# A change to a kernel

A Trainium2 kernel in Tile. Each change is traced through the code before it is run; then its result is given, and at the end why.

## The inputs

From the reference program:

~~~python
D_MODEL = 1024
BATCH = 1
SEQ = 256
DEPTH = 1
CHUNK = 64
N_MEM = 256
N_BRANCH = 4
MIX_W = D_MODEL // 2
CONV_WIDTH = 31
GLA_H = 4
GLA_DK = MIX_W // (2 * GLA_H)
GLA_DV = MIX_W // GLA_H
GLA_LOWRANK = 16
GLA_TAU = 16.0
SB_DH = 64
SB_H = MIX_W // SB_DH
SB_BLOCK = 128
LRU_BLOCKS = 8
LRU_BW = MIX_W // LRU_BLOCKS
LRU_CONV = 4
LRU_C = 8.0
MEM_H = 4
MEM_DH = D_MODEL // MEM_H
N_EXPERTS = 32
TOP_K = 4
MOE_FF = D_MODEL
SWIGLU_LIMIT = 7.0
SWIGLU_ALPHA = 1.702
MOE_BLOCK = 128
LN_EPS = 1e-5
DEEPNORM_ALPHA = (2 * DEPTH) ** 0.25
DEEPNORM_BETA = (8 * DEPTH) ** -0.25
IN_SIZES = (MIX_W, MIX_W,
            GLA_H * GLA_DK, GLA_H * GLA_DK, GLA_H * GLA_DV, GLA_H * GLA_DV, GLA_LOWRANK,
            SB_H * SB_DH, SB_H * SB_DH, SB_H * SB_DH,
            MIX_W, MIX_W,
            N_BRANCH * D_MODEL)
IN_COLS = sum(IN_SIZES)
SPLIT_POINTS = tuple(int(v) for v in np.cumsum(IN_SIZES)[:-1])
kernel_name = "hybrid_streaming_encoder_deepnorm_moe"
~~~

The reference program's inputs, by name, type and shape:

~~~text
x: float32 [1, 256, 1024]
mem: float32 [1, 256, 1024]
ln0_g: float32 [1024]
ln0_b: float32 [1024]
w_in: float32 [1, 1024, 9232]
b_in: float32 [1, 9232]
conv_a_w: float32 [1, 31, 512]
conv_a_b: float32 [1, 512]
ln_a_g: float32 [1, 512]
ln_a_b: float32 [1, 512]
gla_wa2: float32 [1, 16, 256]
gla_ba: float32 [1, 256]
gla_norm_g: float32 [1, 128]
conv_d_w: float32 [1, 4, 512]
conv_d_b: float32 [1, 512]
lru_wa: float32 [1, 8, 64, 64]
lru_ba: float32 [1, 512]
lru_wx: float32 [1, 8, 64, 64]
lru_bx: float32 [1, 512]
lru_lambda: float32 [1, 512]
w_branch: float32 [1, 4, 512, 1024]
w_out: float32 [1, 1024, 1024]
b_out: float32 [1, 1024]
ln1_g: float32 [1, 1024]
ln1_b: float32 [1, 1024]
ca_wq: float32 [1, 1024, 1024]
ca_wk: float32 [1, 1024, 1024]
ca_wv: float32 [1, 1024, 1024]
ca_wo: float32 [1, 1024, 1024]
ln2_g: float32 [1, 1024]
ln2_b: float32 [1, 1024]
router_w: float32 [1, 1024, 32]
router_b: float32 [1, 32]
moe_w1: float32 [1, 32, 1024, 2048]
moe_b1: float32 [1, 32, 2048]
moe_w2: float32 [1, 32, 1024, 1024]
moe_b2: float32 [1, 32, 1024]
ln3_g: float32 [1, 1024]
ln3_b: float32 [1, 1024]
~~~

## The kernel

This version passes the check below. Parts that the changes do not touch are left out, as marked.

~~~python
from contextlib import ExitStack
import concourse.bass as bass
import concourse.tile as tile
from concourse import mybir
from concourse._compat import with_exitstack
F32 = mybir.dt.float32
F32R = mybir.dt.float32r
BF16 = mybir.dt.bfloat16
I32 = mybir.dt.int32
AF = mybir.ActivationFunctionType
ALU = mybir.AluOpType
AX = mybir.AxisListType
ET = mybir.EngineType
PSUM = bass.MemoryType.PSUM
P = 128
D = 1024
T = 256
NT = 2
KD = 8
NE = 32
# ... lines 21 to 27 left out
ALPHA = 2.0 ** 0.25
# ... lines 29 to 34 left out
for _name, _w in (("b0", 20), ("b1", 52), ("blr", 1), ("ln0g", 8), ("ln0b", 8), ("caw", 124), ("cab", 4),
# ... lines 36 to 41 left out
def hybrid_layer_kernel(ctx: ExitStack, tc: tile.TileContext, t, dbg=None):
    nc = tc.nc
    V, A, G, PE, S = nc.vector, nc.scalar, nc.gpsimd, nc.tensor, nc.sync
    ctx.enter_context(tc.manual_schedule())
    def dump(name, ap):
        if dbg and name in dbg:
            S.dma_start(dbg[name], ap)
    xrow = t["x"].rearrange("b (n p) d -> p (b n) d", p=P)
    cp = ctx.enter_context(tc.tile_pool(name="consts", bufs=1))
    slots = {}
    def open_ring(names, **kw):
        pool = ctx.enter_context(tc.tile_pool(name="ring_" + names[0], bufs=1, reuse_waits="tile", **kw))
        slots.update((n, pool) for n in names)
    def slot(where, shape, name, dt=F32):
        return slots[where].tile(shape, dt, tag=where, name=name)
    def hi_lo(where, name, n=2 * D):
        w = slot(where, [P, 2, n], name, F32R)
        return w[:, 0, :], w[:, 1, :]
    def by_k(pair):
        return tuple(a.rearrange("p (k t) -> p k t", k=KD) for a in pair)
    open_ring(["m", "raw0", "raw1", "W0", "W1", "W2"])
    pre = ctx.enter_context(ExitStack())
    pmm = pre.enter_context(tc.tile_pool(name="pmm", bufs=2, space=PSUM, reuse_waits="tile"))
    pax = pre.enter_context(tc.tile_pool(name="pax", bufs=2, space=PSUM, reuse_waits="tile"))
    pzs = ExitStack()
    pz = pzs.enter_context(tc.tile_pool(name="pz", bufs=4, space=PSUM, side="right", reuse_waits="tile"))
# ... lines 68 to 77 stand in the diff
        return cols[:rows, o:o + 1]
    def bias_col(c):
        return col("b0", c // P) if c < 2560 else col("b1", (c - 2576) // P)
    ident = cp.tile([P, P], F32, name="ident")
    G.memset(ident, 0.0)
    G.affine_select(out=ident, in_=ident, compare_op=ALU.not_equal, fill=1.0, base=0, pattern=[[-1, P]],
                    channel_multiplier=1)
    eps = cp.tile([P, 1], F32, name="eps")
    G.memset(eps, EPS)
    def aggr(pool, st, tag):
        mv = pool.tile([P, 2], F32, tag=tag + "mv", name=tag + "mv", bufs=2)
        V.bn_aggr(mv, st)
        rstd = pool.tile([P, 1], F32, tag=tag + "rs", name=tag + "rs", bufs=2)
        A.activation(rstd, mv[:, 1:2], AF.Sqrt, bias=eps)
        return mv[:, 0:1], rstd
    def norm(x, mean, rstd):
        V.reciprocal(rstd, rstd)
        V.tensor_scalar(x, x, mean, rstd, ALU.subtract, ALU.mult)
    def split(src, hi, lo):
        A.copy(hi, src)
        V.tensor_tensor(lo, src, hi.bitcast(F32), ALU.subtract)
    def mm3(out, wa, xa, ks, first=True, last=True):
        (wh, wl), (xh, xl) = wa, xa
        for i in ks:
            PE.matmul(out, wh(i), xh(i), start=first and i == ks[0], stop=False)
        for i in ks:
            PE.matmul(out, wh(i), xl(i), start=False, stop=False)
        for i in ks:
            PE.matmul(out, wl(i), xh(i), start=False, stop=last and i == ks[-1])
    class Unit:
        def __init__(self, src, k, c, run):
            self.src, self.k, self.c, self.run = src, k, c, run
            self.i = len(queue)
        def load(self):
            where = "m" if self.i == 2 else f"raw{(self.i - (self.i > 2)) % 2}"
            self.raw = slot(where, [P, self.k * self.c], "w_f")
            S.dma_start(self.raw, self.src)
        def split(self):
            hi, lo = hi_lo(f"W{self.i % 3}", "w_hl")
            n = self.k * self.c * POOL_PART // 16
# ... lines 118 to 124 stand in the diff
                G.tensor_tensor(lo[:, :n], self.raw[:, :n], hi.bitcast(F32)[:, :n], ALU.subtract)
            if n < self.k * self.c:
                V.tensor_tensor(lo[:, n:], self.raw[:, n:], hi.bitcast(F32)[:, n:], ALU.subtract)
            self.w = tuple(a.rearrange("p (k c) -> p k c", k=self.k) for a in (hi, lo))
    queue = []
    chains, conv, heavy = [], [None], []
    def advance():
        for c in sorted(chains, key=lambda c: c is conv[0]):
            if c is conv[0] and heavy:
                heavy.pop()
                continue
            try:
                next(c)
            except StopIteration:
                chains.remove(c)
    def finish(c):
        while c in chains:
            advance()
    st_ = {"load": 0, "split": 0, "done": 0}
    def prime(nl, ns):
        while st_["load"] < min(nl, len(queue)):
            queue[st_["load"]].load()
            st_["load"] += 1
        while st_["split"] < min(ns, len(queue)):
            queue[st_["split"]].split()
            st_["split"] += 1
    def step(n=1):
        for _ in range(n):
            i = st_["done"]
            prime(i + 3, i + 2)
            advance()
            prime(i + 4, i + 3)
            r = queue[i].run(queue[i].w)
            next(r)
            advance()
            for _ in r:
                pass
            st_["done"] += 1
    def cm(ps, j, w, x, k, off=0):
        sl = slice(off + j * P, off + (j + 1) * P)
        mm3(ps[:, j, :], (lambda i: w[0][:, i, sl], lambda i: w[1][:, i, sl]),
            (lambda i: x[0][:, i, :], lambda i: x[1][:, i, :]), range(k))
    def tm(ps, n, w, x, k):
        sl = slice(n * P, (n + 1) * P)
        mm3(ps[:, n, :], (lambda i: x[0][:, i, sl], lambda i: x[1][:, i, sl]),
            (lambda i: w[0][:, i, :], lambda i: w[1][:, i, :]), range(k))
    pms, pmi = [(pz, "z")], [0]
    def psum():
        pool, tag = pms[pmi[0] % len(pms)]
        pmi[0] += 1
        return pool.tile([P, 2, T], F32, tag=tag, name="ps_mm")
    def to_cm(xn, n, dst, g, b, alloc=None):
        for q in range(2):
            ps = alloc() if alloc else pax.tile([P, 4, P], F32, tag="ax", name="ps_tr")
            for j in range(4):
                k = 4 * q + j
                PE.transpose(ps[:, j, :], xn[:, k * P:(k + 1) * P], ident)
            for j in range(4):
                k = 4 * q + j
                o = dst[:, k, n * P:(n + 1) * P]
                if q:
                    V.tensor_scalar(o, ps[:, j, :], col(g, k), col(b, k), ALU.mult, ALU.add)
                else:
                    A.activation(o, ps[:, j, :], AF.Identity, bias=col(b, k), scale=col(g, k))
# ... lines 189 to 192 left out
    def unit_in(q, f, token_major=False):
        def run(w):
            ps = psum()
            for j in range(2):
                (tm if token_major else cm)(ps, j, w, hx, KD)
                if j == 0:
                    yield
            f(ps)
        queue.append(Unit(wi[q], KD, 256, run))
# ... lines 202 to 204 left out
    held = {}
# ... lines 206 to 209 left out
    def eva_g(q):
        def f(ps):
            sg = ttile(ap, 512, "a_sg").rearrange("p (b t) -> p b t", b=2)
            for j in range(2):
                c = 2 * q + j
                A.activation(sg[:, j, :], ps[:, j, :], AF.Sigmoid, bias=bias_col(512 + c * P))
                V.scalar_tensor_tensor(u[:, c, 30:286], held["v", q][:, j, :], bias_col(c * P), sg[:, j, :], ALU.add, ALU.mult)
        return f
    def ttile(pool, n, tag, bufs=None, dt=F32):
        return pool.tile([P, n], dt, tag=tag, name=tag, bufs=bufs)
    def b4(a):
# ... lines 221 to 236 stand in the diff
            V.bn_stats(sts[n][:, j, :], xt[n][:, j * 512:(j + 1) * 512])
        mr0.append(aggr(cp, sts[n], "l0"))
# ... lines 239 to 253 stand in the diff
    G.memset(ones, 1.0 / 512.0)
    nones = bp.tile([P, P], F32, name="nones")
    G.memset(nones, -1.0)
    ntri = bp.tile([P, P], F32, name="ntri")
    G.affine_select(out=ntri, in_=nones, compare_op=ALU.is_ge, fill=0.0, base=0, pattern=[[-1, P]],
                    channel_multiplier=1)
    identb = bp.tile([P, P], BF16, name="identb")
    G.tensor_copy(identb, ident)
    zmask = bp.tile([P, 3, P], BF16, name="zmask")
    G.memset(zmask, 0.0)
    for j in (0, 2):
        G.affine_select(out=zmask[:, j, :], in_=zmask[:, j, :], compare_op=ALU.is_gt, fill=NEG, base=0,
                        pattern=[[1, P]], channel_multiplier=-1)
    cmaskf = bp.tile([P, P], F32, name="cmaskf")
    G.memset(cmaskf, 1.0)
    G.affine_select(out=cmaskf, in_=cmaskf, compare_op=ALU.is_ge, fill=0.0, base=0, pattern=[[1, P]],
                    channel_multiplier=-1)
# ... lines 271 to 281 left out
    def small_loads():
        S.dma_start(wlr, t["w_lr"])
        S.dma_start(wa2, t["gla_wa2"])
        S.dma_start(bb[:, 0, :], t["b_in"][0:1, 1536:2048].to_broadcast([P, 512]))
        S.dma_start(bb[:, 1, :], t["b_in"][0:1, 3600:4112].to_broadcast([P, 512]))
        for m in range(2):
            for par in range(2):
                S.dma_start(lru[par * 64:(par + 1) * 64, m], t[("lru_wa", "lru_wx")[m]].rearrange("(j q) c d -> q c j d", q=2)[par])
    ap = br.enter_context(tc.tile_pool(name="br_a", bufs=1))
# ... lines 291 to 293 left out
    def ysplit(n, src):
        yh[n] = ap.tile([P, 4, T], F32R, tag="yhi", bufs=2, name=f"yh{n}")
        yl[n] = ap.tile([P, 4, T], F32R, tag="ylo", bufs=2, name=f"yl{n}")
        split(src, yh[n], yl[n])
# ... lines 298 to 310 left out
    def chain_a():
# ... lines 312 to 315 left out
        V.tensor_tensor(ca, ca, ps_m[:, None, :].to_broadcast([P, 4, T]), ALU.subtract)
# ... lines 317 to 326 left out
        V.tensor_tensor(ca, ca, rs[:, None, :].to_broadcast([P, 4, T]), ALU.mult)
# ... lines 328 to 331 left out
        A.activation(sq, ca, AF.Sigmoid)
# ... lines 333 to 337 left out
    xc_ = br.enter_context(ExitStack())
    tcp = xc_.enter_context(tc.tile_pool(name="br_c", bufs=1, reuse_waits="tile"))
# ... lines 340 to 351 left out
    def ec_v(q):
        def f(ps):
            V.tensor_tensor(vc[:, :, q * 256:(q + 1) * 256], ps,
                            bb[:, 1:2, q * 256:(q + 1) * 256].to_broadcast([P, 2, 256]), ALU.add)
        return f
    zm = zmask.rearrange("p a b -> p (a b)")
    def chain_c():
        yh[2] = ap.tile([P, 4, T], F32R, tag="yhi", bufs=2, name="yh2")
        yl[2] = ap.tile([P, 4, T], F32R, tag="ylo", bufs=2, name="yl2")
        prev = None
        for hp in range(5):
            args, sps = [], []
            if hp < 4:
                for par in range(2):
                    rows = slice(par * 64, par * 64 + 64)
                    arg = pz.tile([P, 384], F32, tag="z", name="ps_z")
                    PE.matmul(arg[:, 0:256], kc[rows, hp, 0:P], qc[rows, hp, :], start=True, stop=False, skip_group_check=True)
                    PE.matmul(arg[:, 256:384], kc[rows, hp, P:T], qc[rows, hp, P:T], start=False, stop=False, skip_group_check=True)
                    args.append(arg)
                for arg in args:
# ... lines 372 to 374 left out
                    sps.append(ab)
            yield
            ws = []
            if prev is not None:
                for arg in prev:
                    w = ttile(tcp, 384, "c_w", 2)
                    A.activation(w, arg, AF.Exp)
                    ws.append(w)
# ... lines 383 to 387 left out
            for arg, ab in zip(args, sps):
# ... lines 389 to 392 left out
            for arg, ab in zip(args, sps):
                PE.matmul(arg, ntri, ab, start=False, stop=False, skip_group_check=True)
                PE.matmul(arg[:, P:T], nones, ab[:, 256:384], start=False, stop=True, skip_group_check=True)
            if prev is not None:
# ... lines 397 to 402 left out
                split(ps, yh[2][:, hp - 1, :], yl[2][:, hp - 1, :])
            prev = args
            yield
    xs = ctx.enter_context(ExitStack())
    tb = xs.enter_context(tc.tile_pool(name="br_b", bufs=1, side="right", reuse_waits="tile"))
# ... lines 408 to 411 left out
    def chain_b0():
        split(wlr, wlr_hi, wlr_lo)
# ... lines 414 to 426 left out
        for j in range(2):
            sl = slice(j * T, (j + 1) * T)
            V.tensor_scalar(e1[:, sl], ps_x[:, j, :], col("gba", j), 0.0, ALU.add, ALU.min)
            A.activation(e2[:, sl], ps_x[:, j, :], AF.Abs, bias=col("gba", j))
        A.activation(e2, e2, AF.Exp, scale=-1.0)
        A.activation(e2, e2, AF.Ln, bias=1.0)
        yield
        yield
        V.tensor_tensor(e1, e1, e2, ALU.subtract)
        V.tensor_tensor_scan(b16, rst, e1, 0.0, ALU.mult, ALU.add)
        b3 = b16.rearrange("p (c s) -> p c s", s=64)
        V.tensor_tensor(e3.rearrange("p (c s) -> p c s", s=64), b3[:, :, 63:64].to_broadcast([P, 8, 64]), b3, ALU.subtract)
        A.activation(e1, b16, AF.Exp, scale=1.0 / 16.0)
        A.activation(e2, b16, AF.Exp, scale=-1.0 / 16.0)
        A.activation(e3, e3, AF.Exp, scale=1.0 / 16.0)
    def eb_q(ps):
        for j in range(2):
            V.scalar_tensor_tensor(qd[:, j, :], ps[:, j, :], bias_col(1024 + j * P), e1[:, j * T:(j + 1) * T], ALU.add, ALU.mult)
        chains.append(chain_b())
# ... lines 446 to 449 left out
    def eb_v(q):
        def f(ps):
            V.tensor_tensor(vb[:, :, q * 256:(q + 1) * 256], ps,
                            bb[:, 0:1, q * 256:(q + 1) * 256].to_broadcast([P, 2, 256]), ALU.add)
        return f
    def eb_r(q):
        def f(ps):
            for j in range(2):
                c = 2 * q + j
                A.activation(sil[:, c, :], ps[:, j, :], AF.Sigmoid, bias=bias_col(2048 + c * P))
# ... lines 460 to 464 left out
    def chain_b():
# ... lines 466 to 469 left out
        for par in range(2):
            ps = pax.tile([P, 4, P], F32, tag="ax", name="ps_st")
            rows = slice(par * 64, (par + 1) * 64)
            for n in range(NT):
                for j in range(2):
                    tk = slice(n * P, (n + 1) * P)
# ... lines 476 to 482 left out
        ps = pax.tile([P, 4, P], F32, tag="ax", name="ps_ke")
# ... lines 484 to 486 left out
        A.copy(ket, ps.rearrange("p (n j) c -> p n j c", n=NT))
# ... lines 488 to 491 left out
        for c in range(3):
            ps = pax.tile([P, 2, P], F32, tag="ax", name="ps_kv")
            n, rows = c // 2, slice((c % 2) * 64, (c % 2) * 64 + 64)
# ... lines 495 to 505 left out
        for n in range(NT):
            for par in range(2):
                hr = slice(par * 64, par * 64 + 64)
# ... lines 509 to 518 left out
                A.copy(ob[:, n].rearrange("p (j q) v -> p q j v", q=2)[:, par], ps)
# ... lines 520 to 533 left out
        G.tensor_tensor(obf, obf, ms[:, :, None].to_broadcast([P, 8, P]), ALU.mult)
# ... lines 535 to 537 left out
        while not sil_ready:
            yield
        yb = b4(ttile(tb, 4 * T, "st"))
        for n in range(NT):
            ps = psum().rearrange("p a (b c) -> p (a b) c", c=P)
# ... lines 543 to 549 left out
    td = xs.enter_context(tc.tile_pool(name="br_d", bufs=1, side="right", reuse_waits="tile"))
# ... lines 551 to 559 left out
    def ed_g(q):
        def f(ps):
            for j in range(2):
                A.activation(gl[:, 2 * q + j, :], ps[:, j, :], AF.Gelu_apprx_tanh, bias=bias_col(4624 + q * 256 + j * P))
            if q == 1:
                gl_ready.append(1)
        return f
    gl_ready = []
    def chain_d():
# ... lines 569 to 578 left out
        A.activation(l_e, l_e, AF.Exp, scale=-1.0)
# ... lines 580 to 592 left out
        while len(chains_c_done) < 2:
            yield
            yield
        t2 = xd2.enter_context(tc.tile_pool(name="br_d2", bufs=1, reuse_waits="tile"))
        dr, di, th = (b4(ttile(t2, 4 * T, n)) for n in ("d_r", "d_i", "d_th"))
        ri = (dr, di)
        for m in range(2):
            for q in range(2):
                ps = psum()
                for j in range(2):
                    c = 2 * q + j
                    for par in range(2):
                        rows = slice(par * 64, (par + 1) * 64)
                        PE.matmul(ps[rows, j, :], lru[rows, m, c, :], xc[rows, c, :], start=True, stop=True,
                                  skip_group_check=True)
                for j in range(2):
                    c = 2 * q + j
                    A.activation(ri[m][:, c, :], ps[:, j, :], AF.Sigmoid, bias=col(("lba", "lbx")[m], c))
# ... lines 611 to 621 left out
        heavy.append(1)
        V.scalar_tensor_tensor(th, di, 1.0, th, ALU.add, ALU.mult)
        A.activation(th, th, AF.Sqrt, scale=-1.0)
# ... lines 625 to 627 left out
        heavy.append(1)
# ... lines 629 to 633 left out
        while not gl_ready:
            yield
            yield
        heavy.append(1)
# ... lines 638 to 641 left out
        heavy.append(1)
        ysplit(3, th)
    def unit_gate(n, q):
        def run(w):
            ps = psum()
            cm(ps, 0, w, hx, KD)
            yield
            cm(ps, 1, w, hx, KD)
            g = ap.tile([P, 2, T], F32, tag="gate", name="gate", bufs=4)
            gates[n, q] = g
            for j in range(2):
                A.activation(g[:, j, :], ps[:, j, :], AF.Sigmoid, bias=bias_col(5136 + n * D + q * 256 + j * P))
        queue.append(Unit(wi[20 + 4 * n + q], KD, 256, run))
    def unit_wb(n, hf, first):
        def run(w):
            for qq in range(2):
                ps = psum()
                for j in range(2):
                    cm(ps, j, w, (yh[n], yl[n]), 4, off=256 * qq)
                if qq == 0:
                    yield
                q = 2 * hf + qq
                g = gates[n, q]
                m = merged[:, 2 * q:2 * q + 2, :]
                if first:
                    V.tensor_tensor(m, ps, g, ALU.mult)
                else:
                    V.tensor_tensor(g, ps, g, ALU.mult)
                    G.tensor_tensor(m, m, g, ALU.add)
        queue.append(Unit(t["w_branch"][2 * n + hf], 4, 512, run))
# ... lines 672 to 685 left out
        unit_in(18 + q, ed_g(q))
    for i, n in enumerate((2, 1, 3, 0)):
        if n == 0:
            for q in range(4):
                unit_gate(n, q)
            unit_wb(n, 0, False)
            unit_wb(n, 1, False)
        else:
            for hf in range(2):
# ... lines 695 to 719 stand in the diff
    pm4 = pm4s.enter_context(tc.tile_pool(name="pm4", bufs=4, space=PSUM, side="right", reuse_waits="tile"))
    pms[:] = [(pm4, "mm")] * 4 + [(pmm, "mm")] * 2
    xd2 = br.enter_context(ExitStack())
    chains_c_done += [1, 1]
    until(NMIX - 6)
    assert not chains, chains
    xd2.close()
    xs.close()
    open_ring(["X", "f", "h"], side="right")
# ... lines 729 to 759 stand in the diff
            cm(ps, 0, w, mx, KD)
            yield
            cm(ps, 1, w, mx, KD)
            A.copy(kT[:, 2 * q:2 * q + 2, :], ps)
        queue.append(Unit(t["ca_wk"][q], KD, 256, run))
    def unit_out(q):
        def run(w):
            sl = slice(q * 256, (q + 1) * 256)
            ps = psum()
            tm(ps, 0, w, merged_x, KD)
            yield
            tm(ps, 1, w, merged_x, KD)
            for n in range(NT):
                V.tensor_tensor(h[:, n, sl], h[:, n, sl], ps[:, n, :], ALU.add)
                V.bn_stats(st1[n][:, q, :], h[:, n, sl])
        queue.append(Unit(t["w_out"][q], KD, 256, run))
    def unit_q(q):
        def run(w):
            ps = psum()
            cm(ps, 0, w, h1x, KD)
            yield
            cm(ps, 1, w, h1x, KD)
# ... lines 782 to 796 stand in the diff
            (lambda i: w[0][:, i, :], lambda i: w[1][:, i, :]), ks, first, last)
    def eva_o(q, n, ps):
        sl = slice(q * 256, (q + 1) * 256)
        V.scalar_tensor_tensor(h[:, n, sl], h[:, n, sl], ALPHA, ps, ALU.mult, ALU.add)
# ... lines 801 to 820 stand in the diff
                half(pss[0][0], 0, w2[0], range(8), True, True)
                eva_o(2, 0, pss[0][0])
                h_in(0, 0, 4)
                half(pss[1][0], 0, w2[1], range(8), True, True)
                eva_o(3, 0, pss[1][0])
                ln2_stats(0)
                yield
                h_in(1, 0, 4)
                half(pss[0][1], 1, w2[0], range(8), True, True)
                eva_o(2, 1, pss[0][1])
                h_in(0, 4, 8)
                half(pss[1][1], 1, w2[1], range(4), True, False)
                logits(0, 0, 8)
                logits(1, 0, 4)
                h_in(1, 4, 6)
                half(pss[1][1], 1, w2[1], range(4, 8), False, True)
                ln2_norm(0)
                choice[0] = choose(0)
                eva_o(3, 1, pss[1][1])
                h_in(1, 6, 8)
                ln2_stats(1)
                place(0)
                logits(1, 4, 6)
                logits(1, 6, 8)
            else:
                yield
        queue.append(Unit(t["ca_wo"][q], KD, 256, run))
    unit_k(0)
    for q in range(4):
        unit_out(q)
    for q in range(1, 4):
        unit_k(q)
# ... lines 853 to 863 stand in the diff
    br.close()
    open_ring(["k", "v", "A", "E", "b"])
    rt = ctx.enter_context(tc.tile_pool(name="routing", bufs=1, reuse_waits="tile"))
    merged_x = by_k(hi_lo("A", "merged_hl"))
    for q in range(4):
        sl = slice(2 * q, 2 * q + 2)
# ... lines 870 to 876 stand in the diff
        names = small_ if is_small else big
        taken[is_small] += 1
        return names[(taken[is_small] - 1) % len(names)]
    free_ranks = {c: [r for r in range(NE) if CAPS[r] == c] for c in set(CAPS)}
    groups = []
    for kind in GROUPS:
        groups.append([(free_ranks[c].pop(0), c) for c in KINDS[kind]])
    assert not any(free_ranks.values()), free_ranks
    units = [u for g in groups for u in g]
    def tiles(which, i):
        return [(which, units[i][0], k) for k in range(KD // 2)]
# ... lines 888 to 894 left out
    w1, w2, index, gb3 = [[] for _ in range(NE)], [[] for _ in range(NE)], {}, []
    loaded = [0]
    def expert_rows(name, r, rows, e=None):
# ... lines 898 to 903 left out
        return t[name][bass.ds(e, 1), rows, :].rearrange("o p c -> (o p) c")
    def load_experts(n):
        while loaded[0] < min(n, len(stream)):
            which, r, k = stream[loaded[0]]
            loaded[0] += 1
            where = next_slot(which == 1)
            rows = slice(k * 256, (k + 1) * 256)
            if which == 0:
                w = slot(where, [P, 2, 2 * D], "w1")
                S.dma_start(w, expert_rows("moe_w1", r, rows).rearrange("(p j) c -> p j c", j=2))
                w1[r].append(w)
            elif which == 2:
                w = slot(where, [P, 2, 2 * D], "gb3")
                for j in range(2):
                    S.dma_start(w[:, j, :D], t["ln3_" + "gb"[j]].rearrange("(o d) -> o d", o=1).to_broadcast([P, D]))
                gb3.append(w)
            else:
                w = slot(where, [P, 2, D], "w2")
                S.dma_start(w, expert_rows("moe_w2", r, rows).rearrange("(p j) c -> p j c", j=2))
                w2[r].append(w)
    def pairs(ws):
        return lambda k: ws[k // 2][:, k % 2, :]
    def feature_tile(f0, k):
        f = f0 + k // 2 * 256 + k % 2
        return slice(f, f + 255, 2)
    rwf, rwg = (p3.tile([P, KD, NE], F32, name=n) for n in ("rw", "rwg"))
    rb = p3.tile([P, NE], F32, name="rb")
    rsum = p3.tile([NE, 2], F32, name="rsum")
    rgb = p3.tile([P, 2, NE], F32, name="rgb")
    gb2 = slot("b", [P, 2, D], "gb2")
    gb2p = rt.tile([P, 2, KD // 2, 2], F32, name="gb2p")
    b1f = slot("E", [96, 2 * D], "b1f")
    tri = p3.tile([P, P], BF16, name="tri")
    onesb = p3.tile([P, P], BF16, name="onesb")
    ones32 = p3.tile([P, NE], F32, name="ones32")
    iota = rt.tile([P, T + FB], F32, name="iota")
    aident = rt.tile([P, P], F32, name="aident")
    b12 = rt.tile([P, 2 * D], BF16, name="b12")
# ... lines 942 to 944 left out
    tie = p3.tile([P, NE + 1], F32, name="tie")
    ecol = p3.tile([P, 2], BF16, name="ecol")
    caps = p3.tile([1, NE], F32, name="caps")
    def chain_const():
        S.dma_start(rwf, t["router_w"])
        S.dma_start(rb, t["router_b"].rearrange("(o d) -> o d", o=1).to_broadcast([P, NE]))
        for j in range(2):
            S.dma_start(gb2[:, j, :], t["ln2_" + "gb"[j]].rearrange("(o d) -> o d", o=1).to_broadcast([P, D]))
            S.dma_start(gb2p[:, j], t["ln2_" + "gb"[j]].rearrange("(k p j) -> p k j", p=P, j=2))
        o = _COLS["ln2g"]
        G.tensor_tensor(rwg, rwf, cols[:, o:o + KD, None].to_broadcast([P, KD, NE]), ALU.mult)
        G.memset(tri, 1.0)
        G.affine_select(out=tri, in_=tri, compare_op=ALU.is_gt, fill=0.0, base=0, pattern=[[1, P]], channel_multiplier=-1)
        G.memset(onesb, 1.0)
        G.memset(ones32, 1.0)
        G.iota(iota, pattern=[[1, T + FB]], base=-int(BIG), channel_multiplier=0, allow_small_or_imprecise_dtypes=True)
        G.memset(aident, 0.0)
        G.affine_select(out=aident, in_=aident, compare_op=ALU.not_equal, fill=ALPHA, base=0, pattern=[[-1, P]],
# ... lines 963 to 966 left out
        for j in range(4):
            rows = slice(32 * j, 32 * j + 32)
# ... lines 969 to 981 left out
        for j in range(3):
            S.dma_start(b1f[32 * j:32 * j + 32, :], t["moe_b1"])
        yield
        yield
        ps = pax.tile([NE, 2], F32, tag="ax", name="ps_rs")
# ... lines 987 to 989 left out
        for rows in (96, 64, 32):
            for q in range(2):
                yield
                sl = slice(q * D, (q + 1) * D)
                A.copy(b1s[:rows, sl], b1f[:rows, sl])
                if rows > 32:
                    V.tensor_tensor(b1f[:rows - 32, sl], b1f[:rows - 32, sl], b1s[:rows - 32, sl], ALU.subtract)
        S.dma_start(b2, t["moe_b2"])
        ps = pax.tile([P, 2, NE], F32, tag="ax", name="ps_rgb")
        for j in range(2):
            PE.matmul(ps[:, j, :], rsum[:, j:j + 1].to_broadcast([NE, P]), ident[:NE, :NE], start=True, stop=True)
        V.tensor_scalar(rgb[:, 0, :], ps[:, 0, :], -1.0, None, ALU.mult)
        V.tensor_tensor(rgb[:, 1, :], ps[:, 1, :], rb, ALU.add)
    chains.append(chain_const())
    step(5)
    h1x = by_k(hi_lo("A", "h1T_hl"))
    hf = slot("f", [P, KD, T], "h1T_f")
    g1, b1 = bcast("ln1_g"), bcast("ln1_b")
    def chain_ln1():
        mr = [aggr(p3, st1[n], "l1") for n in range(NT)]
# ... lines 1010 to 1012 left out
        to_cm(h[:, 0, :], 0, hf, "ln1g", "ln1b")
        yield
        to_cm(h[:, 1, :], 1, hf, "ln1g", "ln1b")
        for q in range(2):
            sl = slice(4 * q, 4 * q + 4)
            split(hf[:, sl, :], h1x[0][:, sl, :], h1x[1][:, sl, :])
        for n in range(NT):
            G.tensor_tensor(h[:, n, :], h[:, n, :], g1, ALU.mult)
            G.tensor_tensor(h[:, n, :], h[:, n, :], b1, ALU.add)
            dump(f"h1_{n}", h[:, n, :])
# ... lines 1023 to 1029 stand in the diff
        pr = p3.tile([P, NT, T], F32, tag="pr", name="pr", bufs=4)
        ps = pax.tile([P, NT, T], F32, tag="ax", name="ps_sc")
        for n in range(NT):
            for j in range(2):
                PE.matmul(ps[:, n, :], qT[:, 2 * hd + j, n * P:(n + 1) * P], kT[:, 2 * hd + j, :], start=j == 0, stop=j == 1)
        mx_ = p3.tile([P, NT], F32, tag="mx", name="mx", bufs=2)
        sm = p3.tile([P, NT], F32, tag="sm", name="sm", bufs=2)
        V.tensor_reduce(mx_, ps, AX.X, ALU.max, negate=True)
        for n in range(NT):
# ... lines 1039 to 1046 stand in the diff
            for m in range(2):
                PE.transpose(ps[:, m, n * P:(n + 1) * P], pr[:, n, m * P:(m + 1) * P], ident)
# ... lines 1049 to 1062 stand in the diff
    st2 = [p3.tile([P, 4, 6], F32, tag="st", bufs=4, name=f"st2{n}") for n in range(NT)]
    scr = p3.tile([P, 1], F32, name="scr")
    h2T = [None]
    mr2, choice, ps_lg = {}, {}, {}
    def ln2_stats(n):
        mv = p3.tile([P, 2], F32, tag="l2mv", name="l2mv", bufs=2)
        V.bn_aggr(mv, st2[n])
        rstd = p3.tile([P, 1], F32, tag="l2rs", name="l2rs", bufs=2)
        A.activation(rstd, mv[:, 1:2], AF.Sqrt, bias=eps)
        mr2[n] = (mv[:, 0:1], rstd)
    def ln2_norm(n):
        mean, rstd = mr2[n]
        nmr = p3.tile([P, 1], F32, tag="l2nm", name="l2nm", bufs=2)
# ... lines 1076 to 1078 left out
    def h_in(n, k0, k1):
        ps = psum().rearrange("p a (b c) -> p (a b) c", c=P)
        for k in range(k0, k1):
            PE.transpose(ps[:, k - k0, :], h[:, n, k * P:(k + 1) * P], ident)
        A.copy(h2T[0][:, k0:k1, n * P:(n + 1) * P], ps[:, :k1 - k0, :])
# ... lines 1084 to 1090 left out
    mskb4 = p3.tile([P, NT, 4 * NE], BF16, name="mskb")
# ... lines 1092 to 1096 left out
    def r(nm, w=NE):
        return p3.tile([P, w], F32, tag="r_" + nm, name="r_" + nm, bufs=2)
# ... lines 1099 to 1115 left out
        A.activation(ex, lg, AF.Exp, bias=ng)
        return ex
    def place(n):
        ps = pax.tile([P, NE], F32, tag="ax", name="ps_pos")
# ... lines 1120 to 1128 left out
    step(2)
    assert not chains, chains
    h2T[0] = slot("v", [P, KD, T], "h2T")
    A.activation(scr, eps, AF.Sqrt)
    load_experts(8)
    step(2)
    pm4s.close()
    pacc = ctx.enter_context(tc.tile_pool(name="pacc", bufs=1, space=PSUM, side="right", reuse_waits="tile"))
# ... lines 1137 to 1140 left out
    def onehot(sg, key, group):
        for n in range(NT):
            c0 = 0
            for cap in sorted({c for _, c in group}, reverse=True):
                rs = [r for r, c in group if c == cap]
                w = len(rs) * cap
                V.tensor_tensor(sg[:, n, c0:c0 + w].rearrange("p (e s) -> p e s", s=cap),
                                iota[:, None, :cap].to_broadcast([P, len(rs), cap]),
                                key[:, n, rs[0]:rs[-1] + 1, None].to_broadcast([P, len(rs), cap]), ALU.is_equal)
# ... lines 1150 to 1152 left out
    def gather_mm(pss, sg, w, ns=range(NT)):
        for k, n in [(k, n) for k in range(KD) for n in ns]:
            PE.matmul(pss[k // 4][:, k % 4 * w:(k % 4 + 1) * w], h[:, n, feature_tile(0, k)], sg[:, n, :w],
                      start=n == 0 and k % 4 == 0, stop=n == NT - 1, skip_group_check=True)
    def gather_out(pss, xg, w):
        for i in range(2):
            (V.tensor_copy if i else A.copy)(xg[:, 4 * i:4 * i + 4, :w], pss[i][:, :4 * w].rearrange("p (k s) -> p k s", k=4))
    sg0 = rt.tile([P, NT, P], F32, tag="sg2", name="sg2")
    def onehot0(n):
        V.tensor_tensor(sg0[:, n, :].rearrange("p (e s) -> p e s", s=FB), iota[:, None, :FB].to_broadcast([P, 2, FB]),
                          key[:, n, AHEAD[0]:AHEAD[1] + 1:AHEAD[1] - AHEAD[0], None].to_broadcast([P, 2, FB]), ALU.is_equal)
# ... lines 1164 to 1166 left out
    A.activation(scr, eps, AF.Exp)
    gather_mm(acc[1], sg0, P, [0])
    for n in range(NT):
        if n:
            place(n)
        G.tensor_copy(mskb4[:, n, NE:].rearrange("p (j e) -> p j e", j=3), mskb[:, n, None, :].to_broadcast([P, 3, NE]))
    onehot0(1)
    ex0, ex1 = [exps(n, *choice[n]) for n in range(NT)]
    krow = p3.tile([P, NE + 1], F32, name="krow")
    rank = p3.tile([P, 1], F32, name="rank")
    ps = pax.tile([P, NE + 1], F32, tag="ax", name="ps_cnt")
# ... lines 1178 to 1186 left out
    ps = pax.tile([P, 2 * NE], F32, tag="ax", name="ps_ord")
# ... lines 1188 to 1190 left out
    load_experts(12)
    dump("order", order)
    over = p3.tile([1, NE], F32, name="over")
    novr = p3.tile([1, 1], F32, name="novr")
# ... lines 1195 to 1199 left out
    A.activation(scr, eps, AF.Sigmoid)
# ... lines 1201 to 1206 left out
    open_ring(["n"], side="right")
    mp = ctx.enter_context(tc.tile_pool(name="moe", bufs=1, side="right", reuse_waits="tile"))
    xg = mp.tile([P, KD, P], F32, name="xg")
    ph = ctx.enter_context(tc.tile_pool(name="ph", bufs=1, space=PSUM, reuse_waits="tile"))
    py = ctx.enter_context(tc.tile_pool(name="py", bufs=2, space=PSUM, reuse_waits="tile"))
    def one_bank(shape, name):
        return py.tile(shape, F32, tag="y", name=name)
    def two_banks(name):
        ps = ph.tile([P, 2, 512], F32, tag="h", name=name)
        return [ps[:, i, :] for i in range(2)]
    for k in range(KD):
        o, ps = xg[:, k, :], acc[1][k // 4][:, k % 4 * P:(k % 4 + 1) * P]
# ... lines 1219 to 1226 left out
        ps = one_bank([P, 2 * T], "ps_kgT")[96:]
# ... lines 1228 to 1232 left out
        ps = one_bank([P, 2, NT, NE], "ps_kg")
# ... lines 1234 to 1244 left out
    def up(r, cap, x, weight, hp_=None):
        if hp_ is None:
            hp_ = [one_bank([P, 512], "ps_h") for _ in range(2)] if cap == 128 else []
            hp_ += two_banks("ps_h")
        mi = [(m, i) for m in range(2) for i in range(2)]
        for m, i in mi:
            c = (2 * m + i) * 512
            PE.matmul(up_out(cap, hp_, m, i), sel[:96, r:r + 1].to_broadcast([96, cap]), b1s[:, c:c + 512],
# ... lines 1253 to 1260 left out
    def swiglu(cap, hp_, act):
        for i in range(2 if cap == 128 else 1):
            rows = slice(0, 128 if cap > 32 else 64)
# ... lines 1264 to 1266 left out
            A.activation(sg, g, AF.Sigmoid, scale=GATE_ALPHA)
# ... lines 1268 to 1286 left out
        return mp.tile([P, KD * (P if tag == "at" else FB)], F32, tag=tag, name=tag)[:, :KD * cap].rearrange("p (k s) -> p k s", k=KD)
    def scatter(r, cap, off, tag):
        m = 1 if cap == 128 else 2
        sg = mp.tile([P, NT, P], F32, tag="sc", name="sc")[:, :, :m * cap]
        for n in range(NT):
            V.tensor_scalar(sg[:, n].rearrange("p (a s) -> p a s", a=m), iota[:, None, off:off + cap].to_broadcast([P, m, cap]),
                            key[:, n, r:r + 1], gate[:, n, r:r + 1], ALU.is_equal, ALU.mult)
        ps = one_bank([P, NT, P], "ps_sc")[:m * cap]
# ... lines 1295 to 1297 left out
        A.copy(o, ps)
        return o
    def down(cap, at, weight, tag="y"):
        ps = [one_bank([P, 512], "ps_y") for _ in range(2 if cap == 128 else 1)]
        for k in range(KD):
            w = weight(k)
            for q in range(2):
                if cap == 128:
                    o = ps[q]
                elif cap == 64:
# ... lines 1308 to 1312 left out
        y = mp.tile([P, D if tag == "y" else 512], F32, tag=tag, name=tag)
        if cap == 128:
            A.copy(y[:, :512], ps[0])
            V.tensor_copy(y[:, 512:], ps[1])
        elif cap == 64:
            A.copy(y[:, :512], ps[0])
        else:
            A.copy(y[:64, :512], ps[0][:64, :])
            V.tensor_tensor(y[:64, :512], y[:64, :512], ps[0][64:, :], ALU.add)
        return y
    def combine(cap, y, sc, last=False):
        for n in range(NT):
            for q in range(2):
                if cap == 128:
                    a, b = sc[:, n, :], y[:, q * 512:(q + 1) * 512]
                else:
                    rows = slice(q * cap, q * cap + cap)
                    a, b = sc[rows, n, :], y[rows, :512]
                PE.matmul(acc[n][q], a, b, start=False, stop=last, skip_group_check=True)
    act0 = mp.tile([P, D], F32, name="act0")
    def more_tokens():
        some = [ET.PE, ET.Activation, ET.DVE, ET.SP]
        n_over = nc.values_load(order[0:1, 2 * NE:], engines=some, min_val=0, max_val=NE)
        with tc.If(n_over > 0, preferred_fallthrough_block=False):
            for r in range(NE):
                n_r = nc.values_load(order[0:1, NE + r:NE + r + 1], engines=some, min_val=0, max_val=T)
                with tc.If(n_r > CAPS[r], preferred_fallthrough_block=False):
                    e = nc.values_load(order[0:1, r:r + 1], engines=[ET.Activation], min_val=0, max_val=NE - 1) if r else None
                    def weights(name, c):
                        loads = {}
                        def weight(k):
                            if k // 2 not in loads:
                                w = loads[k // 2] = slot(spare, [P, 2, 2 * D], "w")
                                rows = expert_rows(name, r, slice(k // 2 * 256, k // 2 * 256 + 256), e)
# ... lines 1347 to 1349 left out
                    for off in range(CAPS[r], T, FB):
                        sg = mp.tile([P, NT, P], F32, tag="sc", name="sg1")
                        for n in range(NT):
                            V.tensor_tensor(sg[:, n, :FB], iota[:, off:off + FB], key[:, n, r:r + 1].to_broadcast([P, FB]),
                                            ALU.is_equal)
                        pss = two_banks("ps_g")
                        gather_mm(pss, sg, FB)
                        xo = at_tile(FB, "ao")
                        gather_out(pss, xo, FB)
                        ho = up(r, FB, xo, weights("moe_w1", 2 * D), [one_bank([P, 512], "ps_ho") for _ in range(2)])
# ... lines 1360 to 1363 left out
                        combine(FB, down(FB, at, weights("moe_w2", D), "yo"), so)
    eps3 = mp.tile([P, 1], F32, name="eps3")
    firsts, place_in = {}, {}
    for gi, g in enumerate(groups):
        c0 = 0
        for r, c in g:
            place_in[r] = slice(c0, c0 + c)
# ... lines 1371 to 1373 left out
    for i in range(NE):
# ... lines 1375 to 1406 left out
        if nxt:
            pss = two_banks("ps_g")
# ... lines 1409 to 1411 left out
        at = transpose_act(cap, act0, at_tile(cap, "at"))
# ... lines 1413 to 1422 left out
    def sl(q):
# ... lines 1424 to 1507 left out
~~~

## The check

Each version is built for the chip and then run in the instruction-level simulator with its race detector on. The run must end, and the outputs must be finite and agree with the reference within bounds. A version can fail by a data race, a semaphore race, a deadlock, NaN or inf, wrong values, a read of memory that it has not written, or a refusal by the build. The simulator fills memory that was never written with NaN and refuses most reads of bytes that still belong to an earlier tile. Tile gives a tile its slot at its first write; tiles of one tag take their slots in the order in which the code first writes them, while other ready work may be reordered; a deadlock over slots is found when the kernel is built. The race detector takes semaphore waits and drains, with what follows from them, as order. Queue order serves between TensorE's matmuls and transposes, except in the row-tile case below; on another engine it does not order a compute instruction's write after an earlier compute instruction's read, whatever the distance. It also counts as data races, when nothing orders them, two engines on one PSUM bank and 32-partition quadrant, reads included; two matmuls from different row tiles of one tiling mode into one bank and quadrant; and two Pool instructions in which different Q7 cores both read or both write the same 16 partitions, the cores being counted from each operand's start partition. A wait on an engine's compute instruction covers its earlier compute instructions. Most reads of SBUF or PSUM bytes last written under another tensor's name are refused, padding included.

## Change 1, to the kernel above

~~~diff
--- before.py
+++ after.py
@@ -68,10 +68,15 @@
     br = pre.enter_context(ExitStack())
     bp = br.enter_context(tc.tile_pool(name="branch", bufs=1))
     xs = ctx.enter_context(ExitStack())
-    xp = xs.enter_context(tc.tile_pool(name="xp", bufs=1, side="right"))
+    xp = xs.enter_context(tc.tile_pool(name="xp", bufs=1, side="right", reuse_waits="tile"))
+    dp = ctx.enter_context(tc.tile_pool(name="scratch", bufs=1, space=bass.MemoryType.DRAM))
+    s_mem = dp.tile([P, 2, KD * T], F32, name="s_mem")
+    s_v = dp.tile([P, NT, D], F32, name="s_v")
+    s_h = dp.tile([P, NT, D], F32, name="s_h")
+    mf = xp.tile([P, KD, T], F32, name="memT_f")
+    for i in range(2):
+        S.dma_start(mf[:, 4 * i:4 * i + 4, :], t["memT"][:, 4 * i:4 * i + 4, :])
     xt = [xp.tile([P, D], F32, tag="xt", bufs=2, name=f"xt{i}") for i in range(NT)]
-    for i in range(NT):
-        S.dma_start(xt[i], xrow[:, i, :])
     cols = cp.tile([P, NCOL], F32, name="cols")
     def col(name, j=0, rows=P):
         o = _COLS[name] + j
@@ -118,7 +123,6 @@
             if self.i == 0:
                 A.copy(hi[:, :D], self.raw[:, :D])
                 V.tensor_copy(hi[:, D:], self.raw[:, D:])
-                n = 2 * D
             else:
                 A.copy(hi, self.raw)
             if n:
@@ -221,16 +225,41 @@
         return a.rearrange("p (b t) -> p b t", b=4)
     def b2_(a):
         return a.rearrange("p (b t) -> p b t", b=2)
+    mhl = xp.tile([P, 2, KD * T], F32R, name="memT_hl")
+    mx = mTh, mTl = by_k((mhl[:, 0, :], mhl[:, 1, :]))
+    def unit_v(q):
+        def run(w):
+            ps = psum()
+            tm(ps, 0, w, mx, KD)
+            yield
+            tm(ps, 1, w, mx, KD)
+            vs = xp.tile([P, 2, T], F32, tag="vs", name="vs", bufs=2)
+            A.copy(vs, ps)
+            S.dma_start(s_v[:, :, q * 256:(q + 1) * 256], vs)
+        queue.append(Unit(t["ca_wv"][q], KD, 256, run))
     hTf = xp.tile([P, KD, T], F32, name="hT_f")
     sts = [xp.tile([P, 2, 6], F32, name=f"st0{n}") for n in range(NT)]
+    for q in range(4):
+        unit_v(q)
     for q in range(2):
         unit_in(q, eva_v(q))
         unit_in(2 + q, eva_g(q))
     prime(1, 0)
+    for i in range(NT):
+        S.dma_start(xt[i], xrow[:, i, :])
     S.dma_start(cols, t["cols"])
-    prime(2, 0)
+    prime(3, 0)
+    row0 = [xp.tile([P, D], F32, name="bc_" + n) for n in ("ln0_g", "ln0_b", "b_out")]
+    for o, n in zip(row0, ("ln0_g", "ln0_b", "b_out")):
+        S.dma_start(o, t[n].rearrange("(o d) -> o d", o=1).to_broadcast([P, D]))
     warm = xp.tile([P, 1], F32, name="warm")
     A.activation(warm, eps, AF.Sqrt)
+    for q in range(4):
+        sl = slice(2 * q, 2 * q + 2)
+        split(mf[:, sl, :], mTh[:, sl, :], mTl[:, sl, :])
+    prime(3, 1)
+    S.dma_start(s_mem, mhl.bitcast(F32))
+    step(1)
     mr0 = []
     for n in range(NT):
         for j in range(2):
@@ -239,15 +268,23 @@
         if n == 1:
             norm(xt[0], *mr0[0])
     norm(xt[1], *mr0[1])
-    prime(2, 1)
+    step(1)
+    A.activation(warm, eps, AF.Sigmoid)
     to_cm(xt[0], 0, hTf, "ln0g", "ln0b")
-    to_cm(xt[1], 1, hTf, "ln0g", "ln0b", lambda: pz.tile([P, 4, P], F32, tag="z", name="ps_tr"))
+    to_cm(xt[1], 1, hTf, "ln0g", "ln0b", lambda: psum().rearrange("p a (b c) -> p (a b) c", c=P))
+    for n in range(NT):
+        G.tensor_tensor(xt[n], xt[n], row0[0], ALU.mult)
+    step(1)
     for q in range(2):
         (V.tensor_copy if q else A.copy)(hTh[:, 4 * q:4 * q + 4, :], hTf[:, 4 * q:4 * q + 4, :])
     for q in range(2):
         sl = slice(4 * q, 4 * q + 4)
         V.tensor_tensor(hT[:, sl, :], hTf[:, sl, :], hTh[:, sl, :].bitcast(F32), ALU.subtract)
-    A.activation(warm, eps, AF.Sigmoid)
+    for n in range(NT):
+        G.tensor_tensor(xt[n], xt[n], row0[1], ALU.add)
+        V.scalar_tensor_tensor(xt[n], xt[n], ALPHA, row0[2], ALU.mult, ALU.add)
+        S.dma_start(s_h[:, n, :], xt[n])
+    step(1)
     xs.close()
     bb = bp.tile([P, 2, 512], F32, name="bb")
     ones = bp.tile([P, P], F32, name="ones")
@@ -695,25 +732,25 @@
                 unit_gate(n, 2 * hf)
                 unit_gate(n, 2 * hf + 1)
                 unit_wb(n, hf, i == 0)
-    NMIX = len(queue)
+    NMIX, NV = len(queue), st_["done"]
     def until(n):
         step(n - st_["done"])
     step(1)
     small_loads()
     step(1)
     chains.append(chain_b0())
-    until(4)
+    until(NV + 4)
     pms[:] = [(pmm, "mm")]
     conv[0] = chain_conv()
     chains.append(conv[0])
-    until(7)
+    until(NV + 7)
     chains.append(chain_c())
-    until(16)
+    until(NV + 16)
     chains.append(chain_d())
-    until(18)
+    until(NV + 18)
     sil_ready.append(1)
     merged = slot("m", [P, KD, T], "merged")
-    until(20)
+    until(NV + 20)
     xc_.close()
     pzs.close()
     pm4s = ExitStack()
@@ -729,31 +766,15 @@
     small = ExitStack()
     p3 = small.enter_context(tc.tile_pool(name="p3", bufs=1, side="right", reuse_waits="tile"))
     def bcast(name):
-        o = p3.tile([P, D], F32, tag="bcast", name="bc_" + name, bufs=4)
+        o = p3.tile([P, D], F32, tag="bcast", name="bc_" + name, bufs=2)
         S.dma_start(o, t[name].rearrange("(o d) -> o d", o=1).to_broadcast([P, D]))
         return o
-    mf = slot("f", [P, KD, T], "memT_f")
-    mx = mTh, mTl = by_k(hi_lo("X", "memT_hl"))
+    mhl = slot("X", [P, 2, KD * T], "memT_hl", F32R)
+    mx = by_k((mhl[:, 0, :], mhl[:, 1, :]))
     h = slot("h", [P, NT, D], "h")
+    S.dma_start(h, s_h)
+    S.dma_start(mhl.bitcast(F32), s_mem)
     st1 = [p3.tile([P, 4, 6], F32, tag="st", bufs=4, name=f"st1{n}") for n in range(NT)]
-    def chain_mem():
-        S.dma_start(mf, t["memT"])
-        S.dma_start(h, xrow)
-        g0, b0, bo = bcast("ln0_g"), bcast("ln0_b"), bcast("b_out")
-        for q in range(4):
-            yield
-            yield
-            sl = slice(2 * q, 2 * q + 2)
-            split(mf[:, sl, :], mTh[:, sl, :], mTl[:, sl, :])
-            if q < 2:
-                V.tensor_scalar(h[:, q, :], h[:, q, :], *mr0[q], ALU.subtract, ALU.mult)
-                G.tensor_tensor(h[:, q, :], h[:, q, :], g0, ALU.mult)
-            else:
-                G.tensor_tensor(h[:, q - 2, :], h[:, q - 2, :], b0, ALU.add)
-        yield
-        for n in range(NT):
-            yield
-            V.scalar_tensor_tensor(h[:, n, :], h[:, n, :], ALPHA, bo, ALU.mult, ALU.add)
     def unit_k(q):
         def run(w):
             ps = psum()
@@ -782,15 +803,6 @@
             A.activation(qT[:, 2 * q:2 * q + 2, :], ps, AF.Copy, scale=0.0625)
             chains.append(chain_att(q))
         queue.append(Unit(t["ca_wq"][q], KD, 256, run))
-    def unit_v(q):
-        def run(w):
-            ps = psum()
-            tm(ps, 0, w, mx, KD)
-            yield
-            tm(ps, 1, w, mx, KD)
-            V.tensor_copy(vm[:, :, q * 256:(q + 1) * 256], ps)
-            v_done.append(q)
-        queue.append(Unit(t["ca_wv"][q], KD, 256, run))
     def half(ps, n, w, ks, first, last):
         sl = slice(n * P, (n + 1) * P)
         mm3(ps, (lambda i: oT[0][:, i, sl], lambda i: oT[1][:, i, sl]),
@@ -801,20 +813,24 @@
         V.bn_stats(st2[n][:, q, :], h[:, n, sl])
     def unit_o(q):
         def run(w):
-            ps = [psum()[:, 0, :] for _ in range(NT)]
+            ps = [psum()[:, 0, :] for _ in range(NT)] if q % 2 == 0 else None
             if q == 0:
-                half(ps[0], 0, w, range(6), True, False)
+                w2 = (w, queue[st_["done"] + 1].w)
+                pss = (ps, [psum()[:, 0, :] for _ in range(NT)])
+                parts = [(i, n) for i in range(2) for n in range(NT)]
+                def part(ks, which):
+                    for i, n in which:
+                        half(pss[i][n], n, w2[i], ks, ks[0] == 0, ks[-1] == KD - 1)
+                        if ks[-1] == KD - 1:
+                            eva_o(i, n, pss[i][n])
+                part(range(4), parts[:1])
                 yield
-                half(ps[1], 1, w, range(6), True, False)
-                for n in range(NT):
-                    half(ps[n], n, w, range(6, 8), False, True)
-                    eva_o(q, n, ps[n])
-            elif q == 1:
-                for n in range(NT):
-                    half(ps[n], n, w, range(8), True, True)
-                    eva_o(q, n, ps[n])
-                    if n == 0:
-                        yield
+                part(range(4), parts[1:])
+                advance()
+                part(range(4, 6), parts[:2])
+                advance()
+                part(range(4, 6), parts[2:])
+                part(range(6, 8), parts)
             elif q == 2:
                 w2 = (w, queue[st_["done"] + 1].w)
                 pss = (ps, [psum()[:, 0, :] for _ in range(NT)])
@@ -853,11 +869,8 @@
     for q in range(4):
         unit_q(q)
     for q in range(4):
-        unit_v(q)
-    for q in range(4):
         unit_o(q)
     chains.append(chain_a())
-    chains.append(chain_mem())
     until(NMIX)
     assert not chains, chains
     dump("merged", merged)
@@ -870,7 +883,8 @@
         split(merged[:, sl, :], merged_x[0][:, sl, :], merged_x[1][:, sl, :])
     kT = slot("k", [P, KD, T], "kT")
     vm = slot("v", [P, NT, D], "vm")
-    big = ["E", "X", "W1", "W2", "W0", "A"]
+    S.dma_start(vm, s_v)
+    big = ["X", "A", "W1", "W2", "W0", "E"]
     small_ = ["f", "k", "m", "raw0", "raw1", "v", "n", "b"]
     taken = [0, 0]
     def next_slot(is_small):
@@ -1023,7 +1037,6 @@
     chains.append(chain_ln1())
     step(3)
     qT = slot("m", [P, KD, T], "qT")
-    v_done = []
     oT = []
     def chain_att(hd):
         yield
@@ -1039,8 +1052,7 @@
             A.activation(pr[:, n, :], ps[:, n, :], AF.Exp, bias=mx_[:, n:n + 1], accum_out=sm[:, n:n + 1])
         V.reciprocal(sm, sm)
         V.tensor_tensor(pr, pr, sm[:, :, None].to_broadcast([P, NT, T]), ALU.mult)
-        while hd not in v_done:
-            yield
+        yield
         pt = p3.tile([P, 2, T], F32, tag="pt", name="pt", bufs=2)
         ps = pax.tile([P, 2, T], F32, tag="ax", name="ps_pt")
         for n in range(NT):
@@ -1049,14 +1061,13 @@
         V.tensor_copy(pt, ps)
         yield
         if not oT:
-            oT.extend(by_k(hi_lo("A", "oT_hl")))
+            oT.extend(by_k(hi_lo("E", "oT_hl")))
         ps = pax.tile([P, 2, T], F32, tag="ax", name="ps_ov")
         for j in range(2):
             for m in range(2):
                 PE.matmul(ps[:, j, :], vm[:, m, (2 * hd + j) * P:(2 * hd + j + 1) * P], pt[:, m, :], start=m == 0, stop=m == 1)
         sl = slice(2 * hd, 2 * hd + 2)
         split(ps, oT[0][:, sl, :], oT[1][:, sl, :])
-    step(4)
     load_experts(2)
     step(4)
     load_experts(3)
~~~

### Trace

1. The hunks, in order.
- `xp` gains `reuse_waits`; new DRAM tiles `s_mem`, `s_v`, `s_h`; `mf` moves to `xp`.
- `split` of unit 0 loses `n = 2 * D`.
- `mhl` (F32R) and `unit_v` move to the front as units 0 to 3. New: tag `vs`, `row0`, four `step(1)`, residual built in `xt`, stores to scratch.
- The `until` counts shift by `NV`.
- `bcast` drops to 2 slots; `chain_mem` goes; `h` and slot `X` are filled by DMA.
- The late `unit_v` goes.
- `unit_o(0)` does the work of units 0 and 1 in four PSUM tiles.
- `vm` is loaded from `s_v`; `big` is reordered.
- `v_done` goes; `oT` moves to `E`; one `step(4)` goes.

2. Early queue. Loads go 0→`raw0`, 1→`raw1`, 2→`m`, 3→`raw0`. `prime(3, 1)` splits unit 0. Step 0 then runs `prime(4, 3)`, which loads unit 3 into `raw0` after that split. Without `n = 2 * D`, `G` writes `lo[:, :n]` and `V` writes `lo[:, n:]` under `if n < self.k * self.c`. All 2048 columns are covered.

3. Is `hx` ready before its first reader? The four `step(1)` calls run units 0 to 3, which read only `mx`. All four `split(mf...)` calls precede step 0. `hTh` and `hT` are written before the fourth step, and unit 4 runs after `xs.close()`. So `NV` = 4, and `until(NV + 4)` is again four mixer units in. `mx` is rebound later, when every `unit_v` has run; `unit_k` sees the `X` copy.

4. Residual values. `norm` makes `xt` = (x − mean)·rstd, and `to_cm` transposes it. Then come `* row0[0]`, `+ row0[1]`, and `ALPHA *` with `+ row0[2]`. This is the sequence of the removed `chain_mem`. The `G` writes are traced after the transposes that read the same tile, so Tile records that dependency. Every `G` operand starts at partition 0, so each Q7 core keeps its own 16 partitions. `psum().rearrange(..., c=P)` turns [128, 2, 256] into [128, 4, 128], one bank, as the old lambda gave.

5. Scratch coverage. `s_v[:, :, q*256:(q+1)*256]` for q = 0 to 3 covers 1024 columns. `s_h[:, n, :]` covers n = 0, 1. `s_mem` is written whole, after the four splits that fill k = 0 to 7 of both halves. Each reload is traced after its stores and reads the same tile name. `vs` has 2 slots, and each is freed by its own store.

6. Space. `xp` holds `mf` 8, `xt` 8, `mhl` 16, `vs` 4, `hTf` 8 and `row0` 12 KiB: about 56 KiB against 16 before. The first ring holds 3·8 + 3·16 = 72 KiB. Most tiles of `bp` are in left-out lines, so the total cannot be formed. `ap` opens only after `xs.close()`.

7. Attention timing without `v_done`. A chain needs four `next` calls: yield, scores, `pt`, `oT`. `chain_att(q)` joins at the end of `unit_q(q)`, and each step advances twice.
- Head 0 writes `oT` k 0,1 in step q2; head 1 writes k 2,3 in step q3.
- In step o0, `part(range(4), parts[:1])` reads k 0 to 3, both written.
- The advance at the `yield` finishes head 2 (k 4,5) and scores head 3.
- The first `advance()` gives head 3 its `pt`; the second writes k 6,7, before `part(range(6, 8), parts)`.

No chain is left for `assert not chains`.

8. `unit_o(0)` groups. Four `psum()` tiles come from the six-entry `pms` cycle, one bank each, first written in allocation order. `start` is set only for `ks[0] == 0`, `stop` only for `ks[-1] == 7`. `queue[done + 1].w` exists, since `prime(i + 4, i + 3)` has split through o2. For q = 1 the code reaches `else: yield`. The o units keep their queue indices, because the v units only moved forward, so the `W` slots match the old `big` positions.

9. Slot `E`. `oT` is first written while `unit_q(3)` still has to read `h1x` in `A`, which explains the move. `E` holds `b1f` until `chain_const` ends. That chain has had 10 + 6 + 6 = 22 advances by then, and 8 yields are printed. Lines 963 to 966, 969 to 981 and 987 to 989 may hold more and are left out.

10. Expert loads. `load_experts(2)` now precedes the q units, and `big` starts `X`, `A`. Would two big tiles need slot `A` while `h1x` still has readers? `stream` is left out. The old code bounds it: there `load_experts(2)` preceded the v units, which read `X`, then second in `big`. So at most one of the first two tiles is big. It now takes `X`, whose last reader `unit_k(3)` ran in `step(3)`. `A` can be taken only at `load_experts(3)`, after the q units.

11. Legality of the new DMA operands. The Trainium skill, "DMA: Bandwidth & Descriptors", states that a float32r source is read as float32, that a float32r destination always casts, and that casting is for the GpSimd queue only.
- The store `S.dma_start(s_mem, mhl.bitcast(F32))` is float32 to float32, which is legal.
- The reload `S.dma_start(mhl.bitcast(F32), s_mem)` avoids the cast by viewing the destination as float32.
- The tile in `X` is declared `F32R`, and `cm(ps, 0, w, mx, KD)` in `unit_k` feeds it to `PE.matmul` as float32r.
- Its only writer is an SP copy with a float32 output.

Every other printed float32r operand is written with a float32r output, by `A.copy(hi, src)`, `tensor_copy` or `tensor_tensor(lo, ...)`. Printed `bitcast(F32)` views of such tiles were only read before this change. The bits themselves are already rounded, so the values would be right. The question stays open: a float32r matmul input has a producer that performs no conversion to float32r. The Trainium skill does not say how the build treats that pairing.

12. Weighing. Steps 2 to 5, 7, 8 and 10 close on printed lines. Steps 6 and 9 depend on left-out lines and show slack. Step 11 is the one new operand form that no line closes. The skill treats a write into float32r as a conversion, and this reload skips it. The pairing is present on every schedule and would be met at build time, before any run. The forecast is a refusal at the build over the `X` copy of `mhl`. If the build accepts it, nothing else found stops a pass.

Verdict before the run: the build refuses it (chance of passing: 42 in 100).

### Result

The version passed the check. It also gave the right result on a Trainium2 chip.

## Why change 1 passed

A near version deadlocked:

~~~text
DeadlockException: Deadlock detected!
Tile w_f_4571 (needed by I-4572, InstDMACopy from kernel.py::119) is waiting for a slot of tag 'raw0' of pool 'ring_m' (bufs=1); all of that tag's slots are held by w_f_4395.
Tile oT_hl_4426 (needed by I-4432, InstTensorCopy from kernel.py::102) is waiting for a slot of tag 'A' of pool 'ring_k' (bufs=1); all of that tag's slots are held by h1T_hl_4026.
If the tiles on a line above must be live at the same time, raise bufs= for their tag or give some of them another tag.
  line 1514, in kernel: with tile.TileContext(nc) as tc:
~~~

From that version to this one:

~~~diff
--- before.py
+++ after.py
@@ -885,5 +885,5 @@
     vm = slot("v", [P, NT, D], "vm")
     S.dma_start(vm, s_v)
-    big = ["E", "X", "W1", "W2", "W0", "A"]
+    big = ["X", "A", "W1", "W2", "W0", "E"]
     small_ = ["f", "k", "m", "raw0", "raw1", "v", "n", "b"]
     taken = [0, 0]
@@ -1062,5 +1062,5 @@
         yield
         if not oT:
-            oT.extend(by_k(hi_lo("A", "oT_hl")))
+            oT.extend(by_k(hi_lo("E", "oT_hl")))
         ps = pax.tile([P, 2, T], F32, tag="ax", name="ps_ov")
         for j in range(2):
@@ -1069,6 +1069,7 @@
         sl = slice(2 * hd, 2 * hd + 2)
         split(ps, oT[0][:, sl, :], oT[1][:, sl, :])
+    load_experts(2)
+    step(4)
     load_experts(3)
-    step(4)
     st2 = [p3.tile([P, 4, 6], F32, tag="st", bufs=4, name=f"st2{n}") for n in range(NT)]
     scr = p3.tile([P, 1], F32, name="scr")
~~~

The riskiest place is the first write of `oT`. With `v_done` gone, `chain_att(0)` joins after `unit_q(0)` and needs four `next` calls, at two a step. Its `split(ps, oT[0]..., oT[1]...)` therefore lands inside `unit_q(2)`, while `cm(ps, 1, w, h1x, KD)` and all of `unit_q(3)` still read `h1x` in slot `A`. The deciding rule comes from the code (`bufs=1` per ring tag) and the message: a tile gets its slot only when the holder's readers are done.

The near version kept `hi_lo("A", "oT_hl")`, and the build reported `oT_hl_4426` waiting for tag `A`, held by `h1T_hl_4026`. The likely cycle is this: the blocked `A.copy` holds back head 1's `Exp`, head 1's transposes need `pr`, and the matmuls of `unit_q(3)` stand behind them. The `raw0` wait is likely downstream, a weight split stuck behind the same copy. No program resulted. The earlier kernel also put `oT` in `A`; there `while hd not in v_done` delayed the write until all q units had run.

`hi_lo("E", "oT_hl")` closes it. `E` holds `b1f`, and `chain_const` has had 10 + 6 + 6 = 22 advances against 8 printed yields. Left-out lines of that chain may hold more yields; the build that passed shows that `E` is released without a deadlock. `big` now lists `E` last, so the first expert loads do not take it. `A` is now second in `big`, and `load_experts(3)` has moved behind the `step(4)` that runs the q units; which loads are big depends on `stream`, which is left out.

The trace in hindsight. Step 11 left open a statement that is true but was no fault: "a float32r matmul input has a producer that performs no conversion to float32r". The forecast in step 12, "a refusal at the build", is false. A builder check on the producer was assumed, with no printed line behind it. The Trainium skill, "DMA: Bandwidth & Descriptors", ties a cast to differing source and destination dtypes. In `S.dma_start(mhl.bitcast(F32), s_mem)` both are float32, so it is a plain copy, legal from SP. The bytes were already converted by `split(mf..., mTh..., mTl...)`, as step 11 itself noted. The build accepted the reload and the chip result was right.

Step 9 found the real risk but understated it: the second half of `unit_q(2)` also reads `h1x` after the first `oT` write. The counts in steps 7 and 9 hold on recount.

To carry over. When a change removes a wait and so moves a tile's first write earlier in a one-slot ring, count the steps to that write and check that the slot's holder has no readers left behind it. Judge whether a DMA casts by the dtypes of the two views it is given.
